# A change to a kernel

A Trainium2 kernel in raw Bass. Each change is traced through the code before it is run; then its result is given, and at the end why.

## The inputs

From the reference program:

~~~python
D_MODEL = 2048
BATCH = 1
SEQ = 512
DEPTH = 1
DEC_BATCH = 8
DEC_SEQ = 4
PAST_LEN = 1024
PAGE_SIZE = 128
N_HEADS = 8
N_KV_HEADS = 2
GQA = N_HEADS // N_KV_HEADS
HEAD_DIM = 128
ATTN_W = N_HEADS * HEAD_DIM
KV_W = N_KV_HEADS * HEAD_DIM
GATE_COLS = 3 * N_HEADS
BLOCK_CMP = 32
STRIDE_CMP = 16
CMP_HID = 256
SEL_BLOCK = 64
TOP_N = 16
WINDOW = 512
Q_BLOCK = 128
CONV_CH = D_MODEL - ATTN_W
CONV_W = 31
IN_COLS = ATTN_W + 6 * KV_W + GATE_COLS + 2 * CONV_CH
D_FF = 5632
FFN_CONV_W = 3
N_MEM = 256
MEM_HEADS = 4
MEM_HEAD_DIM = 128
MEM_W = MEM_HEADS * MEM_HEAD_DIM
ATTN_SCALE = HEAD_DIM ** -0.5
MEM_SCALE = MEM_HEAD_DIM ** -0.5
EPS = 1e-6
kernel_name = 'hymba_nsa_conformer_step'
~~~

The reference program's inputs, by name, type and shape:

~~~text
x_prompt: float32 [1, 512, 2048]
x_sample: float32 [8, 4, 2048]
cache_k_cmp: float32 [1, 80, 128, 2, 128]
cache_v_cmp: float32 [1, 80, 128, 2, 128]
cache_k_sel: float32 [1, 80, 128, 2, 128]
cache_v_sel: float32 [1, 80, 128, 2, 128]
cache_k_win: float32 [1, 8, 512, 2, 128]
cache_v_win: float32 [1, 8, 512, 2, 128]
state_conv: float32 [1, 8, 30, 1024]
state_ffn_conv: float32 [1, 8, 2, 5632]
cache_mem_k: float32 [1, 8, 256, 4, 128]
cache_mem_v: float32 [1, 8, 256, 4, 128]
page_table: int32 [8, 8]
mem_prompt: float32 [1, 256, 2048]
norm_mix_g: float32 [1, 2048]
w_in: float32 [1, 2048, 4632]
b_gate: float32 [1, 24]
cmp_k_pe: float32 [1, 32, 128]
cmp_k_w1: float32 [1, 4096, 256]
cmp_k_b1: float32 [1, 256]
cmp_k_w2: float32 [1, 256, 128]
cmp_v_pe: float32 [1, 32, 128]
cmp_v_w1: float32 [1, 4096, 256]
cmp_v_b1: float32 [1, 256]
cmp_v_w2: float32 [1, 256, 128]
conv_w: float32 [1, 31, 1024]
conv_b: float32 [1, 1024]
conv_ln_g: float32 [1, 1024]
conv_ln_b: float32 [1, 1024]
grp_norm_attn_g: float32 [1, 1024]
grp_norm_conv_g: float32 [1, 1024]
w_out: float32 [1, 2048, 2048]
norm_mem_g: float32 [1, 2048]
mem_norm_g: float32 [1, 2048]
w_mq: float32 [1, 2048, 512]
w_mk: float32 [1, 2048, 512]
w_mv: float32 [1, 2048, 512]
w_mo: float32 [1, 512, 2048]
norm_ffn_g: float32 [1, 2048]
w_ffn_gate: float32 [1, 2048, 5632]
w_ffn_up: float32 [1, 2048, 5632]
ffn_conv_w: float32 [1, 3, 5632]
ffn_conv_b: float32 [1, 5632]
w_ffn_down: float32 [1, 5632, 2048]
norm_final_g: float32 [2048]
~~~

## The kernel

This version passes the check below. Parts that the changes do not touch are left out, as marked.

~~~python
from contextlib import ExitStack
import numpy as np
import concourse.bass as bass
from concourse import mybir
F32 = mybir.dt.float32
I32 = mybir.dt.int32
ALU = mybir.AluOpType
ACT = mybir.ActivationFunctionType
AX_X = mybir.AxisListType.X
ds = bass.ds
P = 128
D = 2048
# ... lines 13 to 16 left out
TOK = SEQ + SAMP
HALF = TOK // 2
# ... lines 19 to 34 left out
BLK, STR, HID = 32, 16, 256
# ... lines 36 to 51 left out
STEPS_GU = FT // 2
KEPT = 3
PARTS = [(FT - 2 * KEPT, 2 * KEPT), (0, 14), (14, 10), (24, 14)]
PRODUCTS = 7
# ... lines 56 to 83 left out
    def __init__(self, eng, sem, base=0):
# ... lines 85 to 93 left out
def hybrid_step(nc, A, O):
    _, CONST_AT, _ = constants()
    NCONST = max(b for _, b in CONST_AT.values())
    with ExitStack() as ctx:
# ... lines 98 to 103 left out
        RB = XR[:, KT * TOK + 32:]
# ... lines 105 to 107 left out
        RF = sb("region_f", [P, KT * TOK])
# ... lines 109 to 126 left out
        PS = ctx.enter_context(nc.psum_tensor("ps", [P, 8, 512], F32))
# ... lines 128 to 132 left out
        def stat(*shape):
            n = int(np.prod(shape))
            cursor[0] += n
            return flat(STATS, cursor[0] - n, *shape)
        def flat(t, off, *shape, rows=P):
            n = int(np.prod(shape))
# ... lines 139 to 147 left out
        HTL = flat(RB, 0, KT, TOK)
# ... lines 149 to 246 left out
        OUT_PAIRS = KT // 2
        GU = OUT_PAIRS
        GU_END = GU + 2 * STEPS_GU
        down_plan, g = [], GU_END
# ... lines 251 to 392 left out
        VTF = VT[:, :, :, :].rearrange("p a b c -> p (a b c)")
# ... lines 394 to 501 left out
        AT = flat(RC, 0, 2 * KEPT, TOK)
# ... lines 503 to 507 left out
        HTS = [flat(RF, 2176 * s, 8, HALF) for s in range(3)]
        WS = [flat(RF, 6528, 1024), flat(RF, 7552, 1024), flat(VTF, 0, 1024)]
# ... lines 510 to 512 left out
        EXF = EX[:, :, :].rearrange("p a b -> p (a b)")
        X1, U2, U3, U4 = EXF[:, 40:312], EXF[:, 312:584], EXF[:, 860:1132], EXF[:, 1132:1404]
# ... lines 515 to 533 left out
        s_fw = [[sem(f"ffn_weights_loaded{k}{j}") for j in range(2)] for k in range(2)]
        s_prod = sem("ffn_products")
        s_wsum = sem("weight_sums")
# ... lines 537 to 560 left out
        s_part = sem("partial_copied")
        s_quad = sem("quadrants_formed")
# ... lines 563 to 635 left out
        def ffn_w(k, m, i=None):
            v = RING[:, 2 * k:2 * k + 2, :].rearrange("p j (m i c) -> p j m i c", i=2, c=P)[:, :, 0:m]
            return v if i is None else v[:, :, :, i, :]
        def wsum(ws, k, m):
            return ws[k].rearrange("p (m c) -> p m c", c=P)[:, 0:m, :]
        def prod(k, r):
            return PS[:, (7 * k + r) % 8, 0:HALF]
        def at_body(i, base, n):
            return i * (2 * PRODUCTS) + (PRODUCTS * (GU + 2 * base) + n)
        def deep_sum_at(i, base, r, n):
            return i * 12 + (DSUM0 + 12 * (base - 1) + {0: 0, 1: 4, 6: 8}[r] + n)
        def deep_slot(r, m):
            a, b, c = DEEP[r][2]
            last = 6 if c > b else 5
            if m < 3:
                return a, m
            return (c, 0) if m == last else (b, min(m - 3, 2))
# ... lines 653 to 662 left out
        def _(sp):
# ... lines 664 to 755 left out
            def load_out(k, j, cols):
                sp.dma_start(RING[:, 2 * k + j, :].rearrange("p (m n) -> p m n", m=8),
                             w_halves[:, 1 - j, :, cols]).then_inc(s_fw[k][j], 16)
# ... lines 759 to 769 left out
            with sp.Fori(0, 3) as i:
                for k in range(2):
                    for j in range(2):
                        sp.wait_ge(s_prod, i * (2 * PRODUCTS) + (PRODUCTS * k + (5, 7)[j]))
                        load_out(k, j, ds(i * 512 + (512 + k * 256), 256))
            sp.wait_ge(s_prod, PRODUCTS * OUT_PAIRS)
# ... lines 776 to 796 left out
            sp.wait_ge(s_qp, PRODUCTS * (QMEM + 2))
            for b in range(NB):
                if b == 6:
                    sp.wait_ge(s_mks, NB)
                sp.dma_start(VMR[b], A["cache_mem_v"][0, b].rearrange("(t p) h d -> p t (h d)", p=P)).then_inc(s_vmr[b // 4], 16)
            sp.wait_ge(s_mpv, QB + 2)
            sp.dma_start(FR[0:16, :], A["state_ffn_conv"][0].rearrange("b t c -> (b t) c")).then_inc(s_fr, 16)
            sp.dma_start(FR[16:19, :], A["ffn_conv_w"][0]).then_inc(s_fr, 16)
            sp.dma_start(FR[19:20, :], A["ffn_conv_b"]).then_inc(s_fr, 16)
            w_gu = [w_tiles(A[n_][0]).rearrange("p (j m) n -> p j m n", j=2) for n_ in ("w_ffn_gate", "w_ffn_up")]
            w_dn = A["w_ffn_down"][0]
            def gate_up_slab(i, base, k, j):
                sp.dma_start(RING[:, 2 * k + j, :].rearrange("p (m n) -> p m n", m=8),
                             w_gu[k][:, j, :, ds(i * 256 + base * 256, 256)]).then_inc(s_fw[k][j], 16)
            def load_gate_up(i, base=0):
                sp.wait_ge(s_prod, at_body(i, base - 1, 6))
                gate_up_slab(i, base, 0, 0)
                sp.wait_ge(s_prod, at_body(i, base - 1, 10))
                gate_up_slab(i, base, 0, 1)
                sp.wait_ge(s_wsum, i * 8 + (4 * (GU + 2 * base)))
                gate_up_slab(i, base, 1, 1)
                sp.wait_ge(s_prod, at_body(i, base - 1, 11))
                gate_up_slab(i, base, 1, 0)
            def spill_gated(i):
                sp.wait_ge(s_ar, i * 2 + 2)
                sp.dma_start(GATED[:, ds(i * (2 * TOK), 2 * TOK)], AT[:, 0:2, :].rearrange("p a t -> p (a t)")).then_inc(s_ast, 16)
            for k in range(2):
                sp.wait_ge(s_mop, 24 + 8 * k)
                for j in range(2):
# ... lines 826 to 835 stand in the diff
                spill_gated(i - 1)
            load_gate_up(0, STEPS_GU - KEPT)
            spill_gated(STEPS_GU - KEPT - 1)
            with sp.Fori(1, KEPT) as i:
                load_gate_up(i, STEPS_GU - KEPT)
            def load_down(i, n, gd, rows):
                first = type(i) is int and gd == GU_END
                for k in range(2):
                    for j in range(2):
                        if first and k == 0:
                            sp.wait_ge(s_prod, at_body(0, STEPS_GU - 1, (6, 10)[j]))
                        if first and k == 1 and j == 0:
                            sp.dma_start(XR[:, 8 * TOK:KT * TOK], SPILL[:, 8 * TOK:KT * TOK]).then_inc(s_xs, 16)
                        sp.wait_ge(s_prod, i * (2 * PRODUCTS) + (PRODUCTS * (gd + k - 2) + (4, 7)[j]))
                        sp.dma_start(RING[:, 2 * k + j, 0:n // 2 * 256].rearrange("p (m n) -> p m n", m=n // 2),
                                     rows[:, j, :, ds(i * 512 + k * 256, 256)]).then_inc(s_fw[k][j], 16)
            for c, (f0, n, gd) in enumerate(down_plan):
                rows = w_dn[f0 * P:(f0 + n) * P, :].rearrange("(m j p) n -> p j m n", j=2, p=P)
                if c == 0:
                    sp.wait_ge(s_prod, at_body(0, STEPS_GU - 1, 4))
                    sp.dma_start(XR[:, 0:8 * TOK], SPILL[:, 0:8 * TOK]).then_inc(s_xs, 16)
                load_down(0, n, gd, rows)
                if c + 1 < len(PARTS):
                    g0, m, _ = down_plan[c + 1]
                    if c == 0:
                        sp.wait_ge(s_ast, X_DONE + 16 * (STEPS_GU - KEPT))
                    sp.wait_ge(s_prod, PRODUCTS * gd)
                    sp.dma_start(part_tiles[c + 1].rearrange("p a t -> p (a t)"), GATED[:, g0 * TOK:(g0 + m) * TOK]).then_inc(s_ald[c], 16)
                with sp.Fori(1, 4) as i:
# ... lines 865 to 872 left out
        def _(pe):
# ... lines 874 to 898 left out
            def product(k, r, lhs, rhs):
                m = rhs.shape[1]
                for t in range(m):
                    mm = pe.matmul(prod(k, r), lhs[:, t, :], rhs[:, t, :], start=(t == 0), stop=(t == m - 1))
                mm.then_inc(s_prod, 1)
            def strassen(i, q, k, lo, hi, sums, ready, ws, clear=None, between=()):
                m = lo.shape[1]
                again = type(i) is not int or q >= 2
                part = q - (PART_SKIP if q >= GU_END else 0)
                def quad(n):
                    pe.wait_ge(s_quad, i * (2 * PRODUCTS) + (PRODUCTS * (q - 1) + n))
                w = ffn_w(k, m)
                pe.wait_ge(s_fw[k][0], i * 16 + 16 * (q // 2 + 1))
                if k == 0 and again:
                    quad(1)
                if k == 1 and again:
                    pe.wait_ge(s_part, i * 2 + (part - 1))
                pe.wait_ge(*ready[0])
                product(k, 0, w[:, 0, :, 0, :], lo[:, :, 0:HALF])
                if between:
                    between[0]()
                pe.wait_ge(s_fw[k][1], i * 16 + 16 * (q // 2 + 1))
                if k == 0 and again:
                    quad(2)
                if k == 1:
                    pe.wait_ge(s_part, i * 2 + part)
                pe.wait_ge(*ready[1])
                product(k, 1, w[:, 1, :, 0, :], hi[:, :, 0:HALF])
# ... lines 927 to 929 left out
                if fifth:
                    pe.wait_ge(s_wsum, 1)
                    pe.wait_ge(*ready[4])
                    product(k, 4, wsum(ws, 0, m), sums[0])
                pe.wait_ge(s_wsum, i * 8 + (4 * q + 2))
# ... lines 935 to 937 left out
                product(k, 2, wsum(ws, 1, m), sums[1])
                pe.wait_ge(s_wsum, i * 8 + (4 * q + 3))
# ... lines 940 to 942 left out
                product(k, 3, w[:, 0, :, 1, :], lo[:, :, HALF:TOK])
                if k or again:
                    quad(3 if k else 6)
                if not fifth:
                    pe.wait_ge(*ready[4])
                    product(k, 4, wsum(ws, 0, m), sums[0])
                pe.wait_ge(s_wsum, i * 8 + (4 * q + 4))
                if k or again:
                    quad(5 if k else 7)
                product(k, 5, wsum(ws, 2, m), hi[:, :, HALF:TOK])
# ... lines 953 to 957 left out
                product(k, 6, w[:, 1, :, 1, :], sums[2])
# ... lines 959 to 996 left out
            def gate_products():
                pe.wait_ge(s_wg, 48)
                pe.wait_ge(s_ps[1], 1)
                for m in range(4):
                    for h in range(2):
                        for j in range(4):
                            mm = pe.matmul(PS[32 * j:32 * j + GATES, 2 + h, 0:HALF], WG[:, 4 * m + j, :],
                                           HTL[:, 4 * m + j, h * HALF:(h + 1) * HALF], start=(m == 0), stop=(m == 3))
# ... lines 1005 to 1010 left out
            def first_group():
                for j in range(4):
# ... lines 1013 to 1018 left out
                    for kt in range(KT):
# ... lines 1020 to 1023 left out
                        for h in range(2):
                            mm = pe.matmul(PS[:, 2 * j + h, 0:HALF], w[:, kt, :], HTL[:, kt, h * HALF:(h + 1) * HALF],
# ... lines 1026 to 1037 left out
            def glu_group(i):
                for j in range(4):
# ... lines 1040 to 1044 left out
                    if type(i) is int and j == 0:
                        for kt in range(KT):
                            if kt == KT // 2:
                                gate_sum()
                            for h in range(2):
                                mm = pe.matmul(PS[:, h, 0:HALF], w[:, kt, :], HTL[:, kt, h * HALF:(h + 1) * HALF],
# ... lines 1051 to 1053 left out
                    tile(j, KT, lambda kt: w[:, kt, :], hrhs(HTL)).then_inc(s_used[j], 1)
# ... lines 1055 to 1134 left out
            lo, hi = HTL[:, 0:8, :], HTL[:, 8:16, :]
            def input_pair(g, q, k):
                top, bottom = RING[:, 2 * k, :], RING[:, 2 * k + 1, :]
                pe.wait_ge(s_slab[2 * k], 16 * (SGR["qkv"] + g + 1))
                input_product(q, 0, top[:, 0:1024], lo[:, :, 0:HALF])
                input_product(q, 1, top[:, 1024:2048], hi[:, :, 0:HALF])
# ... lines 1141 to 1161 left out
                input_product(q, 6, QWS[2], hi[:, :, HALF:TOK], slabs=(2 * k, 2 * k + 1))
            for g in range(5):
# ... lines 1164 to 1167 left out
                for j in range(4):
# ... lines 1169 to 1177 left out
                    tile(j, KT, lambda kt: w[:, kt, :], hrhs(HTL)).then_inc(s_used[j], 1)
# ... lines 1179 to 1217 left out
            for p_ in range(4):
                kind, half = divmod(p_, 2)
                later = NEXT if half else NEXTW
                for l in range(STR):
# ... lines 1222 to 1225 left out
                    first, last = l == 0, l == STR - 1
                    for f in range(HT):
                        c = slice(f * P, (f + 1) * P)
                        for r in ((0, 1, 2), (2, 1, 0))[f]:
# ... lines 1230 to 1233 left out
                            mm = pe.matmul(PS[:, 3 * f + r, 0:rhs.shape[1]], lhs, rhs, start=first, stop=last)
# ... lines 1235 to 1259 left out
            def values(u):
# ... lines 1261 to 1264 left out
                def product(m):
                    k = UJOB[u] + m
                    pe.wait_ge(s_te[k % 2], k // 2 + 1)
                    return pe.matmul(PS[:, 5, :], pieces[m][2], PT_[m][0:pieces[m][1], :], start=(m == 0), stop=(m == len(pieces) - 1))
                for m, (col, n, _) in enumerate(pieces):
# ... lines 1270 to 1274 left out
                    if m >= 2:
                        product(m - 2)
                product(len(pieces) - 2)
                product(len(pieces) - 1).then_inc(s_pv, 1)
# ... lines 1279 to 1424 left out
            def out_pairs(i):
                for k in range(2):
                    between = (lambda: rows_turned(1), sample_squares_summed) if type(i) is int and k == 0 else ()
                    strassen(i, k, k, MIX[:, CT:KT, :], C[:, 0:CT, :], OTS, o_ready, OWS, between=between)
# ... lines 1429 to 1465 left out
            def query_pair(k):
                q, top, bottom = QMEM + k, RING[:, 2 * k, :], RING[:, 2 * k + 1, :]
                pe.wait_ge(s_slab[2 * k], 16 * (SGR["mq"] + 1))
                input_product(q, 0, top[:, 0:1024], lo[:, :, 0:HALF])
                input_product(q, 1, top[:, 1024:2048], hi[:, :, 0:HALF])
# ... lines 1471 to 1476 left out
                input_product(q, 3, bottom[:, 0:1024], lo[:, :, HALF:TOK])
# ... lines 1478 to 1481 left out
                input_product(q, 6, MQW[2], hi[:, :, HALF:TOK], slabs=(2 * k, 2 * k + 1))
# ... lines 1483 to 1599 left out
                    for m in range(2):
                        k = jobs["ffp"] + m
                        tr_bank(k)
                        for a in range(22):
                            ins = turn(bank(k)[:, 20 * a:20 * a + 20], FR[:, (22 * m + a) * P:(22 * m + a + 1) * P])
                        ins.then_inc(s_tr, 1)
            turned(pe, end_of("ffp"))
            half_summed(0)
            def first_pair(q):
                lo, hi = HTL[:, 0:8, :], HTL[:, 8:16, :]
                w = ffn_w(0, 8)
                def by_tiles(r, lhs, rhs, base):
                    for t in range(8):
                        pe.wait_ge(s_h, base + t + 1)
                        mm = pe.matmul(prod(0, r), lhs[:, t, :], rhs[:, t, :], start=(t == 0), stop=(t == 7))
                    mm.then_inc(s_prod, 1)
                pe.wait_ge(s_mev, 32)
                pe.wait_ge(s_hn, 16)
                pe.wait_ge(s_tsum, 1)
                pe.wait_ge(s_wsum, 4 * q + 2)
                product(0, 3, w[:, 0, :, 1, :], lo[:, :, HALF:TOK])
                pe.wait_ge(s_wsum, 4 * q + 4)
                product(0, 5, wsum(WS, 2, 8), hi[:, :, HALF:TOK])
                by_tiles(0, w[:, 0, :, 0, :], lo[:, :, 0:HALF], HBASE["ffn"])
                by_tiles(1, w[:, 1, :, 0, :], hi[:, :, 0:HALF], HBASE["ffn"] + 8)
                pe.wait_ge(s_tsum, 2)
                product(0, 2, wsum(WS, 1, 8), HTS[1])
                pe.wait_ge(s_tsum, 3)
# ... lines 1628 to 1633 stand in the diff
                w, v = ffn_w(0, 8), ffn_w(1, 8)
                a11, a12, a22 = w[:, j, 0:4, half, :], w[:, j, 4:8, half, :], v[:, j, 4:8, half, :]
                b = HTS[2] if r == 6 else HTL[:, 8 * r:8 * r + 8, 0:HALF]
                b11, b21, b22 = b[:, 0:4, 0:QUARTER], b[:, 4:8, 0:QUARTER], b[:, 4:8, QUARTER:HALF]
                s1, s2, s3, s4 = WDEEP[r]
                t1, t2, t3, t4 = HDEEP[r]
                pairs = [(a11, b11), (a12, b21), (s2, t2), (s3, t3), (s1, t1), (s4, b22), (a22, t4)]
                order = [0, 1, 2, 3, 4, 5, 6] if deep_slot(r, 6)[1] == 0 else [0, 1, 2, 3, 4, 6, 5]
                for k in range(2):
                    pe.wait_ge(s_fw[k][j], i * 16 + 16 * (GU // 2 + base + 1))
                for n, m in enumerate(order):
                    if n % 3 == 0:
                        pe.wait_ge(s_quad, before[n // 3])
                    if m in (2, 3, 5):
                        pe.wait_ge(s_dsum, deep_sum_at(i, base, r, {2: 2, 3: 3, 5: 4}[m]))
                    lhs, rhs = pairs[m]
                    for t in range(4):
                        mm = pe.matmul(deep_prod(r, m), lhs[:, t, :], rhs[:, t, :], start=(t == 0), stop=(t == 3))
                    if n >= 5:
                        mm.then_inc(s_prod, 1)
            def body_product(k, r, lhs, rhs):
                for t in range(8):
                    mm = pe.matmul(PS[:, B_BANK[k][r], 0:HALF], lhs[:, t, :], rhs[:, t, :], start=(t == 0), stop=(t == 7))
                mm.then_inc(s_prod, 1)
            def gate_up(i, base=0):
                lo, hi = HTL[:, 0:8, :], HTL[:, 8:16, :]
                last, now = [[at_body(i, base - 1 + b, n) for n in range(15)] for b in range(2)]
                ws_at = i * 8 + (4 * (GU + 2 * base))
                deep_product(i, base, 0, (last[8], last[9], last[10]))
                deep_product(i, base, 1, (last[12], last[13], now[1]))
                w = ffn_w(0, 8)
                pe.wait_ge(s_wsum, ws_at + 2)
                pe.wait_ge(s_quad, last[14])
                body_product(0, 2, wsum(WS, 1, 8), HTS[1])
                pe.wait_ge(s_wsum, ws_at + 3)
                body_product(0, 3, w[:, 0, :, 1, :], lo[:, :, HALF:TOK])
                body_product(0, 4, wsum(WS, 0, 8), HTS[0])
                pe.wait_ge(s_wsum, ws_at + 4)
                pe.wait_ge(s_quad, now[1])
                body_product(0, 5, wsum(WS, 2, 8), hi[:, :, HALF:TOK])
                deep_product(i, base, 6, (now[1], now[2], now[2]))
                w = ffn_w(1, 8)
                pe.wait_ge(s_wsum, ws_at + 7)
                pe.wait_ge(s_quad, now[2])
                body_product(1, 3, w[:, 0, :, 1, :], lo[:, :, HALF:TOK])
                pe.wait_ge(s_quad, now[3])
                body_product(1, 2, wsum(WS, 1, 8), HTS[1])
                pe.wait_ge(s_quad, now[4])
                body_product(1, 4, wsum(WS, 0, 8), HTS[0])
                pe.wait_ge(s_wsum, ws_at + 8)
# ... lines 1684 to 1690 stand in the diff
            with pe.Fori(0, KEPT) as i:
                gate_up(i, STEPS_GU - KEPT)
            for c, (f0, n, gd) in enumerate(down_plan):
                at = part_tiles[c].rearrange("p (m j) t -> p j m t", j=2)
                if c == 0:
                    a_ready = [(s_at, 6 * (KEPT - 1) + r) for r in (1, 3, 5, 4, 2, 6)]
                else:
                    a_ready = [(s_ald[c - 1], X_DONE + 16)] * 2 + [(s_ats, 2 * (f0 + n))] * 4
                if c + 1 < len(PARTS):
                    with pe.Fori(0, 4) as i:
                        for k in range(2):
                            strassen(i, gd + k, k, at[:, 0], at[:, 1], part_sums[c], a_ready, WS)
                    continue
                for i in range(4):
                    for k in range(2):
                        clear = late_turned(i - 1)[1] if i and k == 0 else None
                        strassen(0, gd + 2 * i + k, k, at[:, 0], at[:, 1], part_sums[c], a_ready, WS, clear)
                    pe.wait_ge(s_quad, PRODUCTS * (gd + 2 * i + 1))
                    pe.wait_ge(s_part, gd + 2 * i + 2 - PART_SKIP)
                    if i:
                        pe.wait_ge(s_fg, 4 * i)
                    first, end, _ = late_turned(i)
                    for k in range(first, end):
                        tr_bank(k)
                        if i == 0:
                            for a in range(4):
                                ins = turn(bank(k)[0:18, a * P:(a + 1) * P], GSV[:, 4 * (k - first) + a, :])
                        else:
# ... lines 1719 to 1735 left out
        def _(act):
# ... lines 1737 to 1745 left out
            def first_product(i, q, k):
                at = FFN_FIRST[0] if type(i) is int and q == OUT_PAIRS else 1
                act.wait_ge(s_prod, i * (2 * PRODUCTS) + (PRODUCTS * q + at))
                if type(i) is not int or q:
                    act.wait_ge(s_quad, i * (2 * PRODUCTS) + (PRODUCTS * (q - 1) + 2))
                act.activation(X1, prod(k, 0), ACT.Copy).then_inc(s_part, 1)
# ... lines 1752 to 1776 left out
            for kt in range(0, KT, 2):
                act.activation(HTL[:, kt, :], XT[:, kt, :], ACT.Copy, scale=VEC[:, kt, 0:1]).then_inc(s_gain[0], 1)
# ... lines 1779 to 2071 left out
            def gate_up(i, base=0):
                for r, read in ((0, at_body(i, base - 1, 8)), (1, at_body(i, base, 1)), (6, at_body(i, base, 2))):
                    act.wait_ge(s_prod, at_body(i, base, DEEP_AT[r] + 1))
# ... lines 2075 to 2077 left out
            first_product(0, GU, 0)
            first_product(0, GU + 1, 1)
# ... lines 2080 to 2121 left out
        def _(dve):
# ... lines 2123 to 2141 left out
            def weight_sums(i, q, k, m, ws, middle=None):
                w = ffn_w(k, m)
                a11, a12, a21, a22 = w[:, 0, :, 0, :], w[:, 1, :, 0, :], w[:, 0, :, 1, :], w[:, 1, :, 1, :]
                s1, s2, s4 = [wsum(ws, r, m) for r in range(3)]
                begun = type(i) is not int or q % OUT_PAIRS
                for j in range(2):
                    dve.wait_ge(s_fw[k][j], i * 16 + 16 * (q // 2 + 1))
                if begun:
                    dve.wait_ge(s_prod, i * (2 * PRODUCTS) + (PRODUCTS * (q - 1) + (6 if type(i) is int and q == OUT_PAIRS + 1 else 5)))
                dve.tensor_tensor(s1, a21, a22, ALU.add).then_inc(s_wsum, 1)
                dve.wait_ge(s_wsum, i * 8 + (4 * q + 1))
                if type(i) is int and q == OUT_PAIRS:
                    dve.tensor_tensor(a21, a11, a21, ALU.subtract).then_inc(s_wsum, 1)
                    dve.tensor_tensor(s2, s1, a11, ALU.subtract).then_inc(s_wsum, 1)
                    dve.wait_ge(s_wsum, 4 * q + 3)
                else:
                    dve.tensor_tensor(s2, s1, a11, ALU.subtract).then_inc(s_wsum, 1)
                    if middle:
                        middle()
                    dve.tensor_tensor(a21, a11, a21, ALU.subtract).then_inc(s_wsum, 1)
                    dve.wait_ge(s_wsum, i * 8 + (4 * q + 2))
                if begun:
                    dve.wait_ge(s_prod, i * (2 * PRODUCTS) + (PRODUCTS * (q - 1) + 6))
                dve.tensor_tensor(s4, a12, s2, ALU.subtract).then_inc(s_wsum, 1)
            def done(i, q, r):
                at = FFN_FIRST[r] if type(i) is int and q == OUT_PAIRS else OUT_FIRST[r] if type(i) is int and q == 0 else r + 1
                dve.wait_ge(s_prod, i * (2 * PRODUCTS) + (PRODUCTS * q + at))
            def sums(i, q, r):
                dve.wait_ge(s_quad, i * (2 * PRODUCTS) + (PRODUCTS * q + r))
            def middle(i, q, k):
                done(i, q, 2)
                dve.tensor_tensor(U2, prod(k, 2), X1, ALU.add).then_inc(s_quad, 1)
                done(i, q, 3)
                sums(i, q, 2)
                dve.tensor_tensor(U3, prod(k, 3), U2, ALU.add).then_inc(s_quad, 1)
                done(i, q, 4)
                dve.tensor_tensor(U4, prod(k, 4), U2, ALU.add).then_inc(s_quad, 1)
                sums(i, q, 3)
            def residual_pair(i, q, k, loop, pair=0):
                x = XT[:, ds(i * 4 + 2 * k, 2), :] if type(i) is not int else XT[:, 2 * (pair + k):2 * (pair + k) + 2, :]
                x11, x12, x21, x22 = [x[:, a, h * HALF:(h + 1) * HALF] for a in range(2) for h in range(2)]
                done(i, q, 1)
                dve.tensor_tensor(x11, prod(k, 1), x11, ALU.add).then_inc(s_quad, 1)
                dve.wait_ge(s_part, i * 2 + (q + 1 - (PART_SKIP if q >= GU_END else 0)))
                sums(i, q, 1)
                loop.tick(dve.tensor_tensor(x11, x11, X1, ALU.add))
                middle(i, q, k)
                dve.tensor_tensor(x22, prod(k, 4), x22, ALU.add).then_inc(s_quad, 1)
                sums(i, q, 5)
                loop.tick(dve.tensor_tensor(x22, x22, U3, ALU.add))
                done(i, q, 5)
                dve.tensor_tensor(x12, prod(k, 5), x12, ALU.add).then_inc(s_quad, 1)
                sums(i, q, 6)
                loop.tick(dve.tensor_tensor(x12, x12, U4, ALU.add))
                done(i, q, 6)
                dve.tensor_tensor(x21, prod(k, 6), x21, ALU.add).then_inc(s_quad, 1)
                sums(i, q, 7)
                loop.tick(dve.tensor_tensor(x21, x21, U3, ALU.add))
# ... lines 2200 to 2205 left out
            for kt in range(1, KT, 2):
                dve.tensor_scalar(HTL[:, kt, :], XT[:, kt, :], VEC[:, kt, 0:1], None, ALU.mult).then_inc(s_gain[1], 1)
# ... lines 2208 to 2222 left out
            for kt in range(KT):
# ... lines 2224 to 2227 left out
                dve.tensor_tensor(HTL[:, kt, :], HTL[:, kt, :], RS[:, :], ALU.mult).then_inc(s_h, 1)
# ... lines 2229 to 2275 left out
            b11, b12, b21, b22 = [HTL[:, 8 * j:8 * j + 8, h * HALF:(h + 1) * HALF] for j in range(2) for h in range(2)]
# ... lines 2277 to 2312 left out
            def input_middle(q):
                U2, U3, _ = QU
                dve.wait_ge(s_qp, PRODUCTS * q + 3)
                dve.tensor_tensor(U2, q_bank(q, 2), QX, ALU.add).then_inc(s_qq, 1)
                dve.wait_ge(s_qp, PRODUCTS * q + 4)
                dve.wait_ge(s_qq, PRODUCTS * q + 2)
                dve.tensor_tensor(U3, q_bank(q, 3), U2, ALU.add).then_inc(s_qq, 1)
            def input_last(q):
                c11, c12, c21, c22 = input_tiles(q)
                U2, U3, U4 = QU
                dve.wait_ge(s_qp, PRODUCTS * q + 5)
                dve.tensor_tensor(U4, q_bank(q, 4), U2, ALU.add).then_inc(s_qq, 1)
                dve.wait_ge(s_qq, PRODUCTS * q + 3)
                dve.tensor_tensor(c22, q_bank(q, 4), U3, ALU.add).then_inc(s_qq, 1)
                dve.wait_ge(s_qp, PRODUCTS * q + 6)
                dve.tensor_tensor(c21, q_bank(q, 5), U3, ALU.add).then_inc(s_qq, 1)
                dve.wait_ge(s_qp, PRODUCTS * q + 7)
                dve.wait_ge(s_qq, PRODUCTS * q + 4)
                dve.tensor_tensor(c12, q_bank(q, 6), U4, ALU.add).then_inc(s_qq, 1)
# ... lines 2332 to 2710 left out
            normed(KT, lambda kt: HTL[:, kt, :], lambda kt: XT[:, kt, :], lambda kt: VEC[:, kt, 1:2])
            dve.wait_ge(s_h, HBASE["ffn"])
            b11, b12, b21, b22 = [HTL[:, 8 * j:8 * j + 8, h * HALF:(h + 1) * HALF] for j in range(2) for h in range(2)]
# ... lines 2714 to 2780 left out
            b11, b12, b21, b22 = [HTL[:, 8 * j:8 * j + 8, h * HALF:(h + 1) * HALF] for j in range(2) for h in range(2)]
# ... lines 2782 to 2800 left out
            def half_normed(h, kt, signal):
                cols = slice(h * HALF, (h + 1) * HALF)
                dve.scalar_tensor_tensor(out=HTL[:, kt, cols], in0=XT[:, kt, cols], scalar=VEC[:, kt, 3:4], in1=RS[:, cols],
# ... lines 2804 to 2820 left out
            weight_sums(0, OUT_PAIRS, 0, 8, WS)
# ... lines 2822 to 2831 left out
            dve.tensor_tensor(HTS[1], b12, b11, ALU.add).then_inc(s_tsum, 1)
            dve.wait_ge(s_tsum, 2)
            dve.tensor_tensor(HTS[0], b22, HTS[1], ALU.subtract).then_inc(s_tsum, 1)
            dve.tensor_tensor(HTS[2], b21, HTS[1], ALU.subtract).then_inc(s_tsum, 1)
# ... lines 2836 to 2857 left out
            def deep_sums(i, base, r, free=None):
                j, half, _ = DEEP[r]
                w, v = ffn_w(0, 8), ffn_w(1, 8)
                a11, a12, a21, a22 = w[:, j, 0:4, half, :], w[:, j, 4:8, half, :], v[:, j, 0:4, half, :], v[:, j, 4:8, half, :]
                s1, s2, s3, s4 = WDEEP[r]
                for k in range(2):
                    dve.wait_ge(s_fw[k][j], i * 16 + 16 * (GU // 2 + base + 1))
                if free is not None:
                    dve.wait_ge(s_prod, free)
                dve.tensor_tensor(s1, a21, a22, ALU.add).then_inc(s_dsum, 1)
                dve.wait_ge(s_dsum, deep_sum_at(i, base, r, 1))
                dve.tensor_tensor(s2, s1, a11, ALU.subtract).then_inc(s_dsum, 1)
                dve.tensor_tensor(s3, a11, a21, ALU.subtract).then_inc(s_dsum, 1)
                dve.wait_ge(s_dsum, deep_sum_at(i, base, r, 2))
                dve.tensor_tensor(s4, a12, s2, ALU.subtract).then_inc(s_dsum, 1)
            def first_gate_up():
                gu, q = GU, GU + 1
                loop = Chain(dve, s_fl, OUT_TICKS)
                done(0, gu, 1)
                dve.wait_ge(s_part, gu + 1)
                dve.tensor_tensor(GX[0][:, 2:2 + HALF], prod(0, 1), X1, ALU.add).then_inc(s_quad, 1)
                middle(0, gu, 0)
                gate_part(1, prod(0, 4), U3).then_inc(s_quad, 1)
                done(0, gu, 5)
                sums(0, gu, 4)
                gate_part(0, prod(0, 5), U4).then_inc(s_quad, 1)
                done(0, gu, 6)
                dve.tensor_tensor(GX[1][:, 2:2 + HALF], prod(0, 6), U3, ALU.add).then_inc(s_quad, 1)
                weight_sums(0, q, 1, 8, WS)
                sums(0, gu, 7)
                for t in range(2):
# ... lines 2889 to 2913 stand in the diff
                Q = QUARTER
                c0 = DBLK[0]
                gate0, up0 = c0[:, Q:3 * Q], c0[:, 3 * Q:5 * Q]
                def did(n):
                    dve.wait_ge(s_prod, at_body(i, base, n))
                def read(n):
                    dve.wait_ge(s_quad, at_body(i, base, n))
                def own(n):
                    dve.wait_ge(s_dq, i * 10 + (DQ0 + 10 * (base - 1) + n))
                def block_sums(k, free1, free4):
                    w = ffn_w(k, 8)
                    a11, a12, a21, a22 = w[:, 0, :, 0, :], w[:, 1, :, 0, :], w[:, 0, :, 1, :], w[:, 1, :, 1, :]
                    s1, s2, s4 = [wsum(WS, r, 8) for r in range(3)]
                    for j in range(2):
                        dve.wait_ge(s_fw[k][j], i * 16 + 16 * (GU // 2 + base + 1))
                    dve.wait_ge(s_prod, free1)
                    dve.tensor_tensor(s1, a21, a22, ALU.add).then_inc(s_wsum, 1)
                    dve.wait_ge(s_wsum, ws_at + (4 * k + 1))
                    dve.tensor_tensor(s2, s1, a11, ALU.subtract).then_inc(s_wsum, 1)
                    dve.tensor_tensor(a21, a11, a21, ALU.subtract).then_inc(s_wsum, 1)
                    dve.wait_ge(s_wsum, ws_at + (4 * k + 2))
                    dve.wait_ge(s_prod, free4)
                    dve.tensor_tensor(s4, a12, s2, ALU.subtract).then_inc(s_wsum, 1)
                def deep_blocks(r, n, final):
                    blk = DBLK[r]
                    two = blk.rearrange("p (a t) -> p a t", t=Q)
                    x = {m: deep_prod(r, m) for m in range(7)}
                    b, col = deep_slot(r, 5)
# ... lines 2942 to 2945 left out
                    did(DEEP_AT[r] + 1)
# ... lines 2947 to 2953 left out
                    did(DEEP_AT[r] + 2)
# ... lines 2955 to 2959 left out
                deep_sums(i, base, 6, at_body(i, base, 2))
# ... lines 2961 to 2964 left out
                a0, a1 = [AT[:, ds(i * 2 + t, 1), :].rearrange("p o t -> p (o t)") if kept else AT[:, t, :] for t in range(2)]
                lo, hi = slice(0, HALF), slice(HALF, TOK)
# ... lines 2967 to 2971 left out
                dve.tensor_tensor(a0[:, lo], up0, up1, ALU.add)
                did(5)
                dve.tensor_tensor(U2, bank(0, 2), gate0, ALU.add).then_inc(s_quad, 1)
                did(6)
                read(3)
                dve.tensor_tensor(U3, bank(0, 3), U2, ALU.add).then_inc(s_quad, 1)
                did(7)
                dve.tensor_tensor(U4, bank(0, 4), U2, ALU.add).then_inc(s_quad, 1)
                read(4)
                gate_part(1, bank(0, 4), U3).then_inc(s_quad, 1)
                did(8)
                read(5)
                gate_part(0, bank(0, 5), U4).then_inc(s_quad, 1)
# ... lines 2985 to 2989 left out
                dve.tensor_tensor(GX[1][:, 2:2 + HALF], gate1, U3, ALU.add).then_inc(s_quad, 1)
                read(8)
                conv_tile(i, base, 1, loop)
                did(12)
                dve.tensor_tensor(U2, bank(1, 2), up0, ALU.add).then_inc(s_quad, 1)
                read(9)
                dve.tensor_tensor(U3, bank(1, 3), U2, ALU.add).then_inc(s_quad, 1)
                read(10)
                dve.tensor_tensor(a1[:, lo], up1, U3, ALU.add).then_inc(s_quad, 1)
                if not last:
                    deep_sums(i, base + 1, 0, at_body(i, base, 10))
                did(13)
                dve.tensor_tensor(U4, bank(1, 4), U2, ALU.add).then_inc(s_quad, 1)
                dve.tensor_tensor(a1[:, hi], bank(1, 4), U3, ALU.add).then_inc(s_quad, 1)
                if not last:
                    deep_sums(i, base + 1, 1)
                did(14)
                read(12)
                dve.tensor_tensor(a0[:, hi], bank(1, 5), U4, ALU.add).then_inc(s_quad, 1)
# ... lines 3009 to 3013 left out
                if not kept:
                    dve.tensor_tensor(a1, a1, FC[1], ALU.mult).then_inc(done_, 1)
# ... lines 3016 to 3018 left out
                dve.tensor_tensor(t1, a0[:, hi], a0[:, lo], ALU.subtract).then_inc(s_at, 1)
                dve.tensor_tensor(a1, a1, FC[1], ALU.mult).then_inc(s_at, 1)
                dve.wait_ge(s_at, i * 6 + 3)
                dve.tensor_tensor(a0[:, hi], a1[:, hi], a0[:, hi], ALU.subtract).then_inc(s_at, 1)
                dve.tensor_tensor(t2, a1[:, hi], t1, ALU.subtract).then_inc(s_at, 1)
                dve.wait_ge(s_at, i * 6 + 5)
                dve.tensor_tensor(t4, a1[:, lo], t2, ALU.subtract).then_inc(s_at, 1)
# ... lines 3026 to 3030 left out
            gate_up(KEPT - 1, STEPS_GU - KEPT, kept=True, last=True)
            dve.wait_ge(s_xs, XS0 + 48)
            for c, (f0, n, gd) in enumerate(down_plan[:-1]):
                with dve.Fori(0, 4) as i:
                    loop = Chain(dve, s_fl, i * 8 + (DOWN_TICKS + 32 * c))
                    for k in range(2):
                        weight_sums(i, gd + k, k, n // 2, WS)
                        residual_pair(i, gd + k, k, loop)
            f0, n, gd = down_plan[-1]
            for i in range(4):
                loop = Chain(dve, s_fl, FFN_TICKS - 32 + 8 * i)
                for k in range(2):
                    weight_sums(0, gd + 2 * i + k, k, n // 2, WS)
# ... lines 3044 to 3068 left out
        def _(pool):
# ... lines 3070 to 3115 left out
            pool.wait_ge(s_fw[0][0], 16)
            pool.dma_start(XR[:, 0:MID], SPILL[:, 0:MID]).then_inc(s_xb, 16)
            pool.wait_ge(s_so, 4)
            pool.wait_ge(s_fw[0][1], 16)
            pool.dma_start(XR[:, MID:KT * TOK], SPILL[:, MID:KT * TOK]).then_inc(s_xb, 16)
            for k, dst in enumerate((KMT, VMT)):
                pool.wait_ge(s_mke, k + 1)
                store(O[10 + k][0, 0].rearrange("(a p) h d -> p a (h d)", p=P), dst, s_mst)
            pool.wait_ge(s_mst, 32)
            for n, o in (("cache_k_win", 16), ("cache_v_win", 17)):
                store(O[o][0, :, 0:WIN - NT], A[n][0, :, NT:WIN])
            store(O[18][0, :, 0:PREV - NT, :], A["state_conv"][0, :, NT:PREV, :])
            pool.wait_ge(s_xs, XS0 + 16)
            pool.wait_ge(s_h, HBASE["ffn"] + 16)
            pool.wait_ge(s_tsum, 4)
            for n, r in enumerate((0, 1, 6)):
                b = HTS[2] if r == 6 else HTL[:, 8 * r:8 * r + 8, 0:HALF]
                b11, b12, b21, b22 = [b[:, 4 * j:4 * j + 4, h * QUARTER:(h + 1) * QUARTER] for j in range(2) for h in range(2)]
                t1, t2, t3, t4 = HDEEP[r]
                pool.tensor_tensor(t1, b12, b11, ALU.subtract).then_inc(s_hd, 1)
                pool.tensor_tensor(t3, b22, b12, ALU.subtract).then_inc(s_hd, 1)
                pool.wait_ge(s_hd, HD0 + 4 * n + 1)
                pool.tensor_tensor(t2, b22, t1, ALU.subtract).then_inc(s_hd, 1)
                pool.wait_ge(s_hd, HD0 + 4 * n + 3)
                pool.tensor_tensor(t4, b21, t2, ALU.subtract).then_inc(s_hd, 1)
            for c in range(1, len(PARTS)):
                at = part_tiles[c].rearrange("p (m j) t -> p j m t", j=2)
                pool.wait_ge(s_ald[c - 1], X_DONE + 16)
                for m in range(PARTS[c][1] // 2):
# ... lines 3145 to 3150 stand in the diff
                    pool.tensor_tensor(b12, b22, b12, ALU.subtract).then_inc(s_ats, 1)
                    pool.wait_ge(s_ats, n + 2)
                    pool.tensor_tensor(t4, b21, t2, ALU.subtract).then_inc(s_ats, 1)
            turned(pool, end_of("ffs"))
            store(O[9][0, 0], FSR[0:2, :], s_fss)
            store(O[19][0].rearrange("b t c -> (b t) c"), FSR[2:18, :], s_fss)
            for t in range(1, KT - 2):
                pool.wait_ge(s_fsq, t + 1)
                if t > 1:
                    pool.wait_ge(s_fad, t - 1)
                pool.tensor_tensor(SG[:, :], SG[:, :], SQF[t % 2], ALU.add).then_inc(s_fad, 1)
            pool.wait_ge(s_ust, 16 * (1 + NB))
            for s in range(3):
                pool.wait_ge(s_kst[s], kv_stored(15 + s))
            pool.wait_ge(s_fss, MST_DONE + 32)
            pool.wait_ge(s_out, 16 * stores[0])
_INS = ['x_prompt', 'x_sample', 'cache_k_cmp', 'cache_v_cmp', 'cache_k_sel', 'cache_v_sel', 'cache_k_win', 'cache_v_win',
        'state_conv', 'state_ffn_conv', 'cache_mem_k', 'cache_mem_v', 'page_table', 'mem_prompt',
        'norm_mix_g', 'w_in', 'b_gate', 'cmp_k_pe', 'cmp_k_w1', 'cmp_k_b1', 'cmp_k_w2', 'cmp_v_pe', 'cmp_v_w1', 'cmp_v_b1',
        'cmp_v_w2', 'conv_w', 'conv_b', 'conv_ln_g', 'conv_ln_b', 'grp_norm_attn_g', 'grp_norm_conv_g', 'w_out',
        'norm_mem_g', 'mem_norm_g', 'w_mq', 'w_mk', 'w_mv', 'w_mo', 'norm_ffn_g', 'w_ffn_gate', 'w_ffn_up', 'ffn_conv_w',
        'ffn_conv_b', 'w_ffn_down', 'norm_final_g']
_OUTS = ([(1, SEQ, D), (NB, NT, D)] + [(1, 1, SEQ, KV, DH)] * 6 + [(1, 1, PREV, CCH), (1, 1, FW - 1, FF)]
         + [(1, 1, NMEM, MH, DH)] * 2 + [(1, NB, NT, KV, DH)] * 4 + [(1, NB, WIN, KV, DH)] * 2
         + [(1, NB, PREV, CCH), (1, NB, FW - 1, FF)])
def kernel(**inputs):
    import concourse.bacc as bacc
    from concourse.bass_utils import run_bass_kernel_spmd
# ... lines 3179 to 3190 left out
~~~

## The check

Each version is built for the chip and then run in the instruction-level simulator with its race detector on. The run must end, and the outputs must be finite and agree with the reference within bounds. A version can fail by a data race, a semaphore race, a deadlock, NaN or inf, wrong values, a read of memory that it has not written, or a refusal by the build. The simulator fills memory that was never written with NaN and refuses most reads of bytes that still belong to an earlier tile.

## Change 1, to the kernel above

~~~diff
--- before.py
+++ after.py
@@ -826,10 +826,7 @@
                     gate_up_slab(0, 0, k, j)
             sp.wait_ge(s_mev, 32)
             sp.dma_start(SPILL, XR[:, 0:KT * TOK]).then_inc(s_xs, 16)
-            for k in range(2):
-                for j in range(2):
-                    sp.wait_ge(s_prod, PRODUCTS * (GU + k) + (4, 7)[j])
-                    gate_up_slab(0, 1, k, j)
+            load_gate_up(0, 1)
             spill_gated(0)
             with sp.Fori(2, STEPS_GU - KEPT) as i:
                 load_gate_up(i)
@@ -1628,6 +1625,23 @@
                 product(0, 4, wsum(WS, 0, 8), HTS[0])
                 pe.wait_ge(s_tsum, 4)
                 product(0, 6, w[:, 1, :, 1, :], HTS[2])
+            def first_up(q):
+                lo, hi = HTL[:, 0:8, :], HTL[:, 8:16, :]
+                w = ffn_w(1, 8)
+                for j in range(2):
+                    pe.wait_ge(s_fw[1][j], 16 * (GU // 2 + 1))
+                pe.wait_ge(s_part, q - 1)
+                product(1, 0, w[:, 0, :, 0, :], lo[:, :, 0:HALF])
+                pe.wait_ge(s_part, q)
+                product(1, 1, w[:, 1, :, 0, :], hi[:, :, 0:HALF])
+                pe.wait_ge(s_quad, PRODUCTS * (q - 1) + 6)
+                product(1, 6, w[:, 1, :, 1, :], HTS[2])
+                pe.wait_ge(s_wsum, 4 * q + 3)
+                product(1, 3, w[:, 0, :, 1, :], lo[:, :, HALF:TOK])
+                product(1, 2, wsum(WS, 1, 8), HTS[1])
+                product(1, 4, wsum(WS, 0, 8), HTS[0])
+                pe.wait_ge(s_wsum, 4 * q + 4)
+                product(1, 5, wsum(WS, 2, 8), hi[:, :, HALF:TOK])
             h_ready = [(s_h, HBASE["ffn"] + 8), (s_h, HBASE["ffn"] + 16), (s_tsum, 2), (s_tsum, 1), (s_tsum, 3), (s_tsum, 4)]
             def deep_product(i, base, r, before):
                 j, half, _ = DEEP[r]
@@ -1684,7 +1698,7 @@
                 pe.wait_ge(s_quad, now[6])
                 body_product(1, 5, wsum(WS, 2, 8), hi[:, :, HALF:TOK])
             first_pair(GU)
-            strassen(0, GU + 1, 1, HTL[:, 0:8, :], HTL[:, 8:16, :], HTS, h_ready, WS)
+            first_up(GU + 1)
             pe.wait_ge(s_hd, HD0 + 12)
             with pe.Fori(1, STEPS_GU - KEPT) as i:
                 gate_up(i)
@@ -2889,25 +2903,31 @@
                     conv_tile(0, 0, t, loop)
                 a0, a1 = AT[:, 0, :], AT[:, 1, :]
                 lo, hi = slice(0, HALF), slice(HALF, TOK)
-                done(0, q, 1)
+                def did(n):
+                    dve.wait_ge(s_prod, PRODUCTS * q + n)
+                did(2)
                 dve.wait_ge(s_part, q + 1)
                 dve.tensor_tensor(a0[:, lo], prod(1, 1), X1, ALU.add).then_inc(s_quad, 1)
-                middle(0, q, 1)
-                dve.tensor_tensor(a1[:, hi], prod(1, 4), U3, ALU.add).then_inc(s_quad, 1)
+                did(5)
+                dve.tensor_tensor(U2, prod(1, 2), X1, ALU.add).then_inc(s_quad, 1)
+                sums(0, q, 2)
+                dve.tensor_tensor(U3, prod(1, 3), U2, ALU.add).then_inc(s_quad, 1)
+                sums(0, q, 3)
+                dve.tensor_tensor(a1[:, lo], prod(1, 6), U3, ALU.add).then_inc(s_quad, 1)
                 dve.wait_ge(s_xs, XS0 + 16)
                 deep_sums(0, 1, 0)
-                done(0, q, 5)
-                sums(0, q, 4)
+                did(6)
+                dve.tensor_tensor(U4, prod(1, 4), U2, ALU.add).then_inc(s_quad, 1)
+                dve.tensor_tensor(a1[:, hi], prod(1, 4), U3, ALU.add).then_inc(s_quad, 1)
+                deep_sums(0, 1, 1)
+                did(7)
+                sums(0, q, 5)
                 dve.tensor_tensor(a0[:, hi], prod(1, 5), U4, ALU.add).then_inc(s_quad, 1)
-                sums(0, q, 6)
+                sums(0, q, 7)
                 dve.wait_ge(s_fs, 1)
                 dve.tensor_tensor(a0, a0, FC[0], ALU.mult).then_inc(s_ar, 1)
                 dve.wait_ge(s_fs, 2)
-                done(0, q, 6)
-                dve.tensor_tensor(a1[:, lo], prod(1, 6), U3, ALU.add).then_inc(s_quad, 1)
-                sums(0, q, 7)
                 dve.tensor_tensor(a1, a1, FC[1], ALU.mult).then_inc(s_ar, 1)
-                deep_sums(0, 1, 1)
             def gate_up(i, base=0, kept=False, last=False):
                 loop = Chain(dve, s_fl, i * 14 + (OUT_TICKS + 14 * base))
                 ws_at = i * 8 + (4 * (GU + 2 * base))
@@ -3145,6 +3165,8 @@
                     b11, b12, b21, b22 = [at[:, j, m, h * HALF:(h + 1) * HALF] for j in range(2) for h in range(2)]
                     t1, t2, t4 = [x[:, m, :] for x in part_sums[c]]
                     n = 4 * (PARTS[c][0] // 2 + m)
+                    if c == 1:
+                        pool.wait_ge(s_prod, PRODUCTS * (GU_END + m + 1))
                     pool.tensor_tensor(t1, b12, b11, ALU.subtract).then_inc(s_ats, 1)
                     pool.wait_ge(s_ats, n + 1)
                     pool.tensor_tensor(t2, b22, t1, ALU.subtract).then_inc(s_ats, 1)
~~~

### Trace

1. Hunks in order.
   - SP: four slab loads waiting on `PRODUCTS * (GU + k) + (4, 7)[j]` become `load_gate_up(0, 1)`. This touches RING, s_prod, s_wsum and s_fw.
   - PE: adds `first_up`, with product order 0, 1, 6, 3, 2, 4, 5 into `prod(1, r)`.
   - PE: `first_up(GU + 1)` replaces the `strassen` call, which carried the `h_ready` waits.
   - DVE: the up half of `first_gate_up` is reordered. This touches U2, U3, U4, AT, s_quad, s_ar and s_dsum.
   - Pool: for c == 1, adds a wait on s_prod before each t1.

2. Numbers. GU = 8, STEPS_GU = 22, GU_END = 52, and `at_body(0, 0, n)` = 56 + n. `first_pair` issues 3, 5, 0, 1, 2, 4, 6, so s_prod reaches 57 to 63. `first_up` gives product 0 at 64, 1 at 65, 6 at 66, 3 at 67, 2 at 68, 4 at 69 and 5 at 70. Banks are (7 + r) % 8: r0→7, r1→0, r2→1, r3→2, r4→3, r5→4, r6→5.

3. SP: can a slab land on weights still being read?
   - Slab (0,0) goes at 62, after products 3 and 0 of the gate pair. Its weight sums were waited on by product 5.
   - Slab (0,1) goes at 66, after product 6 at 63.
   - Slab (1,1) goes at s_wsum 40. That alone does not cover up products 1 and 6, but SP has already waited for 66, which does.
   - Slab (1,0) goes at 67, after products 0 and 3. The in-place a21 is sum 39, which product 3 awaits.
   - All four are ordered.

4. Weight sums for q = 9: s1 waits for s_prod 62, so product 4 of the gate pair has read WS[0]. The order is s1 = 37, s2 = 38, a21 = 39, s4 = 40. `first_up` waits 39 before products 3, 2 and 4, and 40 before product 5. The operands are ready.

5. Dropped `h_ready` waits: `first_pair` on the same engine waits s_h up to `HBASE["ffn"] + 16` and s_tsum 4, so HTL and HTS are covered.

6. Bank entry in `first_up`.
   - Bank 7 waits s_part 8, the copy for q = 7. Bank 0 waits s_part 9, the copy of `prod(0, 0)`.
   - Then s_quad 62 is awaited. The gate pair's quads are 57 (bank 1), 58 (bank 2), 59 (bank 3), 60 and 61 (bank 4) and 62 (bank 5).
   - Products 6, 3, 2, 4 and 5 write banks 5, 2, 1, 3 and 4, all released by 62.

7. DVE reads in the new order.
   - `did(2)` = 65 covers product 1; s_part 10 covers X1.
   - `did(5)` = 68 covers products 6, 3 and 2; `did(6)` = 69 covers product 4; `did(7)` = 70 covers product 5.
   - The quads become 64 a0[lo] (bank 0), 65 U2 (bank 1), 66 U3 (bank 2), 67 a1[lo] (bank 5), 68 U4 (bank 3), 69 a1[hi] (bank 3) and 70 a0[hi] (bank 4).
   - `sums(0, q, 2)`, 3, 5 and 7 wait 65, 66, 68 and 70, which match U2, U3, U4 and the last a0 write. The multiplies are ordered.

8. Deadlock? `deep_sums(0, 1, 0)` needs s_fw[0][0] and s_fw[1][0] at 96, so SP must pass 67. PE reaches 70 on quad 62 and weight sums issued earlier on DVE, so the chain moves. The s_dsum order (r = 0, then r = 1) is kept.

9. Who else counts s_quad 64 to 70? `gate_up(1)` on PE does: `deep_product(i, base, 0, (last[8], last[9], last[10]))` gives 64, 65, 66, and `deep_product(i, base, 1, (last[12], last[13], now[1]))` gives 68, 69, 71. The first `body_product` waits `last[14]` = 70. Before the change the up quads were 64 bank 0, 65 bank 1, 66 bank 2, 67 U4 (bank 3), 68 a1[hi] (bank 3 released), 69 a0[hi] (bank 4 released) and 70 a1[lo] (bank 5 released).
   - The values 64, 65 and 66 still mean banks 0, 1 and 2, so deep product 0 is unaffected.
   - The value 68 no longer releases bank 3, because a1[hi] at 69 still reads it.
   - The value 69 no longer releases bank 4, because a0[hi] at 70 still reads it.

10. Does deep product 1 write banks 3 and 4? `DEEP` and `B_BANK` are in lines left out, so only inference is possible.
    - Within the body, 11 reads SBUF `up1`, while 12 and 13 both read `bank(1, 4)`. A wait at 12 therefore releases no bank the body itself was still reading.
    - The old first step does explain the list: 8, 9, 10, 12, 13, 14 are exactly the releases of banks 0, 1, 2, 3, 4 and 5, skipping 67, where bank 3 is read but not finished.
    - Before `now[1]`, PE holds three banks for deep product 0, two for deep product 1 and three for body products 2, 3 and 4. That is eight, which fits deep 0 = 0, 1, 2, deep 1 = 3, 4 and bodies = 5, 6, 7.
    - Deep product 1's third bank waits `now[1]`, so it reuses a bank of deep 0, which is lower. That fits the branch in `deep_slot` for c below b.
    - A table that happens to avoid 3 and 4 here remains possible.

11. Following that layout: after 68, PE issues m = 0 and 1 into bank 3, while a1[hi] (69) may still be reading bank 3. The wait for m = 2 on s_dsum comes after these writes. Then n = 3 waits 69 and s_dsum sum 3. DVE still has s4, `did(7)` and a0[hi] from bank 4 ahead, so `prod(1, 5)` may be overwritten before it is read. The Trainium skill's PSUM page says TensorE writing a bank that VectorE reads is a collision and that hardware does not arbitrate.

12. Later WS writes: products 4 and 5 finish at 69 and 70, the same counts as in `gate_up`. The exact `free1` and `free4` arguments are left out.

13. Pool: m = 0 to 6 waits s_prod 7·53 to 7·59. Part 0 runs pairs 52 to 59, ending at 7·60, and waits on s_ald or s_ats only from part 1 on. The new wait is met and only paces the work.

14. Weighing: loads, weight sums, operands, the Pool wait and liveness all close. The open place is s_quad 68 and 69, whose meaning changed while the waits of `deep_product` for r = 1 did not. The wait list points to banks 3 and 4, so the likeliest first failure is an unordered PE write against a DVE read in PSUM. Wrong values would follow only behind it. If the hidden table avoids those banks, the version passes; its riskiest access is then slab (1,1), closed by `sp.wait_ge(s_prod, at_body(i, base - 1, 10))`.

Verdict before the run: it fails with a data race (chance of passing: 38 in 100).

### Result

The version failed with a data race.

~~~text
PsumBankConflict: PSUM bank conflict (core 0): PE WRITE(ps) and the earlier DVE READ(ps) both use PSUM bank 3, partitions 0-31, and nothing orders them: the earlier instruction is DVE instruction #1708 and engine PE is only synchronized with DVE instructions through #1707.
Prior Instruction I-14472 : DVE TensorTensor out=[dt.float32@region_c_set+816:[[10880, 128], [1, 272]]] in=[dt.float32@ps_set+1536:[[4096, 128], [1, 272]], dt.float32@ext_set+860:[[1628, 128], [1, 272]]] op=AluOpType.add  update:S[quadrants_formed]++1
Current Instruction I-8540 :  PE Matmult wait:S[quadrants_formed]>=R[PE_tmp_8537] out=[dt.float32@ps_set+1536:[[4096, 128], [1, 136]]] in=[dt.float32@xT_region_b_set+13088:[[17440, 128], [1, 136]], dt.float32@weight_ring_set+2048:[[8192, 128], [1, 128]]] start_tensor_calc=True stop_tensor_calc=False tile_size=(128, 128) tile_position=(0, 0) 
~~~

## Trying a fix

Steps 9 to 11 found this. DVE #1708 is quad 69, `a1[:, hi]` reading bank 3 (`ps_set+1536`); #1707 is U4, quad 68, which is where the `last[12]` wait of `deep_product` for r = 1 stops. The same slip at `last[13]` concerns bank 4, so both waits move up.

~~~diff
--- before.py
+++ after.py
@@ -1675,5 +1675,5 @@
                 ws_at = i * 8 + (4 * (GU + 2 * base))
                 deep_product(i, base, 0, (last[8], last[9], last[10]))
-                deep_product(i, base, 1, (last[12], last[13], now[1]))
+                deep_product(i, base, 1, (last[13], last[14], now[1]))
                 w = ffn_w(0, 8)
                 pe.wait_ge(s_wsum, ws_at + 2)
~~~

At 69 both reads of bank 3 are over, and at 70 the read of bank 4 by `a0[:, hi]`. The waits only become stronger. Quad 14 of a body needs products and slabs that PE and SP have already issued without deep product 1, and the next `body_product` waits for it anyway, so no cycle arises. The remaining risk is a second fault in the reordered up pair or in left-out waits of ACT or DVE. Chance of passing: 84 in 100.

The patched version passed the check.

The run confirms that the two later waits clear the reported conflict without a deadlock; the patched version was not run on a chip. The patch cures the fault at its waiter and keeps the change's new order. That deep product 1 enters bank 4 at `last[13]` is an inference from left-out tables, and no run tested the second moved wait alone. The shared `gate_up` carries both waits into every trip, also into those that follow another trip of the body; the change left the body's own order of quads alone, and the kernel passed there with the old waits.

## Why change 1 failed

The rule, from the code: a count on `s_quad` names whichever DVE instruction makes it. Before the change, 68 came after both reads of `prod(1, 4)` and 69 after the read of `prod(1, 5)`, and that order protected the two waits.

A chip could be harmed too: by the skill's PSUM page, a TensorE write and a VectorE read in one bank and quadrant at the same time are a collision that hardware does not arbitrate.

The trace in hindsight. Steps 9 and 11 decided it and hold: step 9 recounted the two values, and step 11 named the pair.

Step 10 inferred the banks of deep product 1 because `DEEP` and `B_BANK` are left out. Its count of eight banks held before `now[1]` is false: deep product 1 waits for `now[1]` before its last block, so PE issues body products 2, 3 and 4 only after that wait. The message confirms bank 3 as its first bank, which closes the doubt that the table might avoid it. Bank 4 as its second stays likely: the patched version moves that wait to 70 as well, but no message names the pair. Step 12 left `free1` and `free4` open; the patched version keeps those arguments and passes in the simulator.

To carry over. When steps that each increment one counter are reordered, list what every value meant before and after, and check each waiter in later code, including the first loop trip that waits on counts from the code before the loop.
